# A change to a kernel

A Trainium2 kernel in Tile. Each change is traced through the code before it is run; then its result is given, and at the end why.

## The inputs

From the reference program:

~~~python
D_MODEL = 1024
BATCH = 1
SEQ = 1024
DEPTH = 1
HEAD_DIM = 64
N_HEADS_DIL = 8
N_HEADS_SB = 8
D_DIL = N_HEADS_DIL * HEAD_DIM
D_SB = N_HEADS_SB * HEAD_DIM
D_MIX = D_DIL + D_SB
DILATION_PATTERNS = ((128, 1), (512, 4), (2048, 16))
SB_BLOCK = 128
N_GROUPS = 4
EXPERTS_PER_GROUP = 8
N_EXPERTS = N_GROUPS * EXPERTS_PER_GROUP
TOP_K = 2
D_FF_EXPERT = D_MODEL // 2
MOE_BLOCK = 128
NORM_EPS = 1e-6
kernel_name = "hymba_dilated_stickbreak_hmoe_block"
_drawn_inputs = setup_inputs
def setup_inputs(seed: int = 0) -> dict:
    key = jax.random.key(seed)
    ks = jax.random.split(key, 16)
    d = D_MODEL
    def nrm(k, shape, std):
        return jax.random.normal(k, shape, jnp.float32) * std
    return {
        "x": nrm(ks[0], (BATCH, SEQ, d), 1.0),
        "c": nrm(ks[1], (BATCH, d), 1.0),
        "w_ada": nrm(ks[2], (DEPTH, d, 6 * d), 0.5 * d ** -0.5),
        "b_ada": nrm(ks[3], (DEPTH, 6 * d), 0.02),
        "g_mix": 1.0 + nrm(ks[4], (DEPTH, d), 0.02),
        "w_in": nrm(ks[5], (DEPTH, d, 3 * D_MIX), d ** -0.5),
        "g_dil_out": 1.0 + nrm(ks[6], (DEPTH, D_DIL), 0.02),
        "g_sb_out": 1.0 + nrm(ks[7], (DEPTH, D_SB), 0.02),
        "w_out": nrm(ks[8], (DEPTH, D_MIX, d), D_MIX ** -0.5),
        "g_ffn": 1.0 + nrm(ks[9], (DEPTH, d), 0.02),
        "w_group": nrm(ks[10], (DEPTH, d, N_GROUPS), d ** -0.5),
        "w_expert": nrm(ks[11], (DEPTH, d, N_EXPERTS), d ** -0.5),
        "w_gate": nrm(ks[12], (DEPTH, N_EXPERTS, d, D_FF_EXPERT), d ** -0.5),
        "w_up": nrm(ks[13], (DEPTH, N_EXPERTS, d, D_FF_EXPERT), d ** -0.5),
        "w_down": nrm(ks[14], (DEPTH, N_EXPERTS, D_FF_EXPERT, d), D_FF_EXPERT ** -0.5),
        "g_final": 1.0 + nrm(ks[15], (d,), 0.02),
    }
def setup_inputs(seed=0):
    import zlib
    import numpy as np
    out = dict(_drawn_inputs(seed))
    spreads = {}
    factors = {'g_mix': 6.093, 'g_dil_out': 8.0, 'g_sb_out': 8.0, 'g_ffn': 6.319, 'g_final': 2.863}
    for name, (base, spread) in spreads.items():
        noise = np.random.default_rng([zlib.crc32(name.encode()), seed]).standard_normal(out[name].shape)
        drawn = base * np.exp(spread * noise) if base else spread * noise
        out[name] = __import__('jax').numpy.asarray(drawn.astype(out[name].dtype))
    for name, factor in factors.items():
        out[name] = (out[name] * factor).astype(out[name].dtype)
    return out
~~~

## The kernel

This version passes the check below. Parts that the changes do not touch are left out, as marked.

~~~python
import numpy as np
import concourse.bass as bass
import concourse.bacc as bacc
import concourse.tile as tile
from concourse import mybir
from concourse.bass_utils import run_bass_kernel_spmd
F32 = mybir.dt.float32
F32R = mybir.dt.float32r
BF16 = mybir.dt.bfloat16
I32 = mybir.dt.int32
U32 = mybir.dt.uint32
AF = mybir.ActivationFunctionType
ALU = mybir.AluOpType
AX = mybir.AxisListType
PSUM = bass.MemoryType.PSUM
DRAM = bass.MemoryType.DRAM
T = 1024
D = 1024
KT = 8
NE = 32
CAP = 96
CAPS = 64
NF = 4
SMALL = tuple(range(NF + 1, NE, 2))
EPS = 1e-6
NSLOT = 49
BIG = 1.0e30
EMPTY = 4095.0
L7 = 3
WG = [1.3, 1.6, 1.3, 1.4, 1.0, 1.0, 1.2, 1.0]
DEF = 0
ORD = ['qabupt', 'qabupt', 'qabupt', 'qabupt', 'qabutp', 'qabutp', 'qabuputu', 'qabutp']
ADAS = [[0, 11, 2, 3], [1, 11, 4, 3], [2, 11, 2, 3]]
BI = 10
LAG = 2
OSP = 18
RP, RU = 6, 0
PO = 1
PO2 = 22
LDS = [6, 6, 11, 14, 18, 22, 28, 33, 33, 34]
PACE = 14
TZ, DZ = 2, 3
NG, NP = 12, 3
W2 = [0, 0]
W3 = [2, 3]
SK = 7
WT = 8
TM = "VVAAAAAA"
P2 = 2
LOADS0 = "10 w0 00 w1 11 01 w2 12 02 13 03 w3 14 04 15 05 16 06 17 07"
LO = 'GGGV'
M1 = "V"
VP = 5
VE = 'AVVAAVVV'
UT = 1
UF = [1, 1, 1, 1, 1, 1, 0.98, 0.91]
GE = 'GGGG'
QS = "AS"
TAIL = "s3 s4 s5 r0-3 o0 y o1 g3-6 o2 s6 s7 x o3 o4 g6-9 o5 o6 o7 o8"
XA, TA, DA = 6, 4, 5
LLX = 34
LT = 0
NT = 0
PLO = ()
class Units:
    def __init__(self, items=()):
        self.items = [i if isinstance(i, tuple) else (i, 1, None) for i in items]
        self.total = sum(i[1] for i in self.items)
        self.spent = 0
    def upto(self, frac):
        while self.items and self.spent + self.items[0][1] / 2 <= frac * self.total:
            fn, cost, ready = self.items[0]
            if ready is not None and not ready():
                return
            self.items.pop(0)
            self.spent += cost
            fn()
    def take(self, n):
        for _ in range(n):
            fn, cost, _ = self.items.pop(0)
            self.spent += cost
            fn()
    def rest(self):
        self.take(len(self.items))
def build(nc, tc, I, out, cap=CAP):
    from contextlib import ExitStack
    ctx = ExitStack()
    pool = lambda name, bufs, **kw: ctx.enter_context(tc.tile_pool(name=name, bufs=bufs, **kw))
    pool("pad", 1).tile([128, 32], F32, name="pad")
    up = pool("u", NSLOT)
    cp = pool("const", 1)
# ... lines 92 to 95 left out
    V, A, G, PE = nc.vector, nc.scalar, nc.gpsimd, nc.tensor
    E_ = dict(S=nc.sync, A=A, G=G, V=V)
    QA, QH = (E_[c] for c in QS)
    GATE = [0]
    def load(dst, src):
        d = nc.sync.dma_start(dst, src)
        if not GATE[0]:
            return
        queue_after(d, act_now())
    def act_now():
        return next(i for i in reversed(nc.cur_bb.bb.instructions) if i.engine == mybir.EngineType.Activation)
    def queue_after(d, ins):
        tc.add_manual_dep(d.ins, ins.name, mybir.DependencyInfo(
            mybir.DependencyClass.Sync, mybir.DependencyReason.DATA), reason="order of transfers")
    def slot(name, dt=F32):
        return up.tile([128, D], dt, name=name, tag="u")
    def bank(name, shape=(128, 512)):
        return pB.tile(list(shape), F32, name=name, tag="b")
    def wide(name):
        return pS.tile([128, 1024], F32, name=name, tag="S")
    def f32(ap):
        return ap.bitcast(F32)
    ident = cp.tile([128, 128], F32, name="ident")
    identb = cp.tile([128, 128], BF16, name="identb")
    negb = cp.tile([128, 128], BF16, name="negb")
    trib = cp.tile([128, 128], BF16, name="trib")
    onesb = cp.tile([128, 128], BF16, name="onesb")
    ones = cp.tile([128, 128], F32, name="ones")
    iot = cp.tile([128, max(NE, cap)], F32, name="iot")
    tid = cp.tile([128, KT], F32, name="tid")
    cols = cp.tile([128, 80], F32, name="cols")
    wr = cp.tile([128, KT, 36], F32, name="wr")
    zc = cp.tile([128, 36], F32, name="zc")
    eps = cp.tile([128, 1], F32, name="eps")
# ... lines 130 to 132 left out
    modc = cp.tile([128, 48], F32, name="modc")
    amix = cp.tile([128, KT], F32, name="amix")
    affn = cp.tile([128, KT], F32, name="affn")
# ... lines 136 to 138 left out
    def rsqrt(dst, ss, n, scale, eng=V):
        t = sp.tile([128, 4, n], F32, name="rs", tag="rs%d" % n)
        v, h, u, q = (t[:, i] for i in range(4))
        eng.tensor_scalar(v, ss, scale, EPS, op0=ALU.mult, op1=ALU.add)
        eng.tensor_scalar(q.bitcast(I32), v.bitcast(I32), -0.5, 1597463007.0, op0=ALU.mult, op1=ALU.add)
        eng.tensor_scalar(h, v, -0.5, None, op0=ALU.mult)
        for i in range(3):
            o = dst if i == 2 else q
            if n == 1:
                eng.tensor_scalar(u, q, q, h, op0=ALU.mult, op1=ALU.mult)
                eng.tensor_scalar(o, u, 1.5, q, op0=ALU.add, op1=ALU.mult)
            else:
                eng.tensor_mul(u, q, q)
                eng.tensor_mul(u, u, h)
                if eng is V:
                    eng.scalar_tensor_tensor(o, u, 1.5, q, op0=ALU.add, op1=ALU.mult)
                else:
                    eng.tensor_scalar(u, u, 1.5, None, op0=ALU.add)
                    eng.tensor_mul(o, u, q)
# ... lines 158 to 169 left out
    def ada(v, k):
        w = slot(f"wada{v}_{k}")
        r = v * 1024 + k * 128
        load(w, I["w_adaT"][r:r + 128, :])
        return w
    def ada_red(w, v, k):
        V.tensor_tensor_reduce(w, w, sc, op0=ALU.mult, op1=ALU.add, scale=1.0, scalar=0.0,
                               accum_out=modc[:, v * 8 + k:v * 8 + k + 1])
    def load_wqk(i):
        raw = slot(f"wqk{i}")
        load(raw, I["wqk"][i])
        return raw
    def load_wv(m, s):
        raw = slot(f"wv{m}_{s}")
        load(raw, I["wv"][m, :, s * 1024:(s + 1) * 1024])
        return raw
# ... lines 186 to 193 left out
    def gain(k):
        ada_red(wa[1, k], 1, k)
        V.tensor_add(mod3[:, 1, k:k + 1], mod3[:, 1, k:k + 1], bad3[:, 1, k:k + 1])
        V.scalar_tensor_tensor(amix[:, k:k + 1], modc[:, 8 + k:9 + k], 1.0, g_mix[:, k:k + 1],
                               op0=ALU.add, op1=ALU.mult)
    def shift(k):
        ada_red(wa[0, k], 0, k)
        V.tensor_add(mod3[:, 0, k:k + 1], mod3[:, 0, k:k + 1], bad3[:, 0, k:k + 1])
    def mod_k(k):
        ada_red(wa[1, k], 1, k)
        ada_red(wa[0, k], 0, k)
        V.tensor_add(mod3[:, 0:2, k], mod3[:, 0:2, k], bad3[:, 0:2, k])
        V.scalar_tensor_tensor(amix[:, k:k + 1], modc[:, 8 + k:9 + k], 1.0, g_mix[:, k:k + 1],
                               op0=ALU.add, op1=ALU.mult)
# ... lines 208 to 212 left out
    rx = cp.tile([128, KT], F32, name="rx")
    dgs = slot("dgs")
    Rps = {}
    def warm(n):
        if n:
            scr = bank("scr")
            for _ in range(n * 4):
                PE.matmul(scr[:, 0:128], onesb, onesb, start=True, stop=True)
    def add_sq(h, ks):
        c = halves[h]
        for k in ks:
            A.activation(sq[k][:, c], xT[k][:, c], AF.Square)
            if k:
                V.tensor_add(sq[0][:, c], sq[0][:, c], sq[k][:, c])
    def sums(h):
        ssx = bank(f"ssx{h}", (128, 4))
        for tt in range(4):
            j = 4 * h + tt
            PE.matmul(ssx[:, tt:tt + 1], sq[0][:, j * 128:(j + 1) * 128], ones[:, 0:1], start=True, stop=True)
        warm(W2[h])
        return ssx
    def over_rows(h, eng):
        Rps[h] = bank(f"Rps{h}")
        for tt in range(4 * h, 4 * h + 4):
            dg = dgs[:, tt * 128:(tt + 1) * 128]
            if eng is A or tt % 2:
                A.activation(dg, ident, AF.Copy, scale=rx[:, tt:tt + 1])
            else:
                V.tensor_scalar_mul(dg, ident, rx[:, tt:tt + 1])
            PE.matmul(Rps[h][:, (tt - 4 * h) * 128:(tt - 4 * h + 1) * 128], ones, dg, start=True, stop=True)
        warm(W3[h])
    add_sq(0, range(KT))
    ss0 = cp.tile([128, 4], F32, name="ss0")
    ps = sums(0)
# ... lines 247 to 254 left out
    def w0_split(i):
        hi, lo = slot(f"w0_{i}h", F32R), slot(f"w0_{i}l", F32R)
        A.activation(hi, wraw[i], AF.Copy)
        E_[LO[i]].tensor_sub(lo, wraw[i], f32(hi))
        wsp[i] = [w.rearrange("p (k c) -> p k c", k=KT if i < 2 else 4) for w in (hi, lo)]
# ... lines 260 to 267 left out
    acc = dp.tile([T, D], F32, name="acc")
    rows = dp.tile([1, 1024], F32, name="rows")
# ... lines 270 to 272 left out
        def fetch(v, k):
            st[v, k] = ada(v, k)
        def red(v, k):
            ada_red(st[v, k], v, k)
# ... lines 277 to 279 left out
        def fin():
            V.tensor_add(modc[:, 16:48], modc[:, 16:48], b_ada[:, 16:48])
            V.scalar_tensor_tensor(affn, modc[:, 32:40], 1.0, g_ffn, op0=ALU.add, op1=ALU.mult)
            nc.sync.dma_start(rows[0].rearrange("(k p) -> p k", p=128), modc[:, 16:24])
        def router():
            sh = slot("shb")
            V.tensor_copy(sh.rearrange("p (k t) -> p k t", k=KT),
                          modc[:, 24:32].unsqueeze(2).broadcast_to([128, KT, 128]))
            ps = bank("zc", (128, 36))
            for k in range(KT):
                PE.matmul(ps, sh[:, k * 128:(k + 1) * 128], wr[:, k, :], start=(k == 0), stop=(k == KT - 1))
            V.tensor_copy(zc, ps)
            V.tensor_mul(wr, wr, affn.unsqueeze(2).broadcast_to([128, KT, 36]))
# ... lines 293 to 295 left out
    def split(raw, name, hi=A, lo=V):
        h = slot(name + "h", F32R)
        l = slot(name + "l", F32R)
        (A.copy if hi is A else hi.tensor_copy)(h, raw)
        lo.tensor_sub(l, raw, f32(h))
        return h, l
    QK, evacs = {}, []
    def flush():
        for fn in evacs:
            fn()
        evacs.clear()
    def qk_alloc(p, which):
        if which == 0:
            QK[p] = dict(sa=slot(f"sa{p}", F32R), sb=slot(f"sb{p}", F32R))
        else:
            QK[p].update({n: slot(f"{n}{p}", F32R) for n in ("ka", "kb", "la", "lb")})
            G.memset(f32(QK[p]["la"][64:128]), 0.0)
            G.memset(f32(QK[p]["lb"][0:64]), 0.0)
# ... lines 314 to 329 left out
        def fetch(which):
            st["raw", which] = load_wqk(2 * p + which)
        def prep(which):
            hi, lo = split(st.pop(("raw", which)), f"w{which}{p}")
            st[which] = (hi.rearrange("p (k c) -> p k c", k=KT), lo.rearrange("p (k c) -> p k c", k=KT))
# ... lines 335 to 355 left out
    VV = {}
    def v_alloc(m):
        for p in (2 * m, 2 * m + 1):
            VV[p] = slot(f"v{p}").rearrange("p (t c) -> p t c", t=KT)
    def v_units(m):
        st = {}
        def fetch():
            for s in (0, 1):
                st["raw", s] = load_wv(m, s)
        def prep():
            for s in (0, 1):
                hi, lo = split(st.pop(("raw", s)), f"wv{m}_{s}", hi=V)
                st["h", s] = hi.rearrange("p (k c) -> p k c", k=4)
                st["l", s] = lo.rearrange("p (k c) -> p k c", k=4)
# ... lines 370 to 385 left out
    oT_dram = dp.tile([4, 128, 4, 256], F32, name="oT_dram")
# ... lines 387 to 389 left out
    S, P, PT = {}, {}, {}
    def info(s):
        p, i = divmod(s, 16)
        if p == KT - 1:
            return p, 2 * (3 - i // 4) + i % 4 // 2, i % 2, False
        return p, i // 2, i % 2, p < 4
    def load_bias(p):
        for hd in (0, 1):
            Bt[p, hd] = slot(f"B{p}_{hd}")
            load(Bt[p, hd], I["bias"][2 * p + hd])
    def qk(s_):
        p, qb, hd, dil = info(s_)
        t = QK[p]
        L = T - 128 * qb
# ... lines 404 to 416 left out
    def soft_a(s_):
        p, qb, hd, dil = info(s_)
        L = T - 128 * qb
# ... lines 420 to 422 left out
        if dil:
            e = e[:, :L]
            st = sp.tile([128, 4], F32, name=f"st{s_}", tag="st", bufs=4)
# ... lines 426 to 434 left out
    def soft_b(s_):
        p, qb, hd, dil = info(s_)
        L = T - 128 * qb
        b, k = P[s_]
        if dil:
            V.reciprocal(k[:, 3:4], k[:, 2:3])
            V.tensor_scalar_mul(b[:, :L], b[:, :L], k[:, 3:4])
        else:
            V.tensor_tensor_scan(k[:, :L], k[:, :L], k[:, :L], 1.0, op0=ALU.mult, op1=ALU.bypass)
            V.tensor_mul(b[:, 1:L], b[:, 1:L], k[:, 0:L - 1])
# ... lines 445 to 466 left out
        ps = bank(f"o{p}_{g}", (128, 256))
# ... lines 468 to 490 left out
    def squares(p, g, src):
        grp = p // 4
        if p % 4 == 0 and grp not in osum:
            osum[grp] = slot(f"osum{grp}").rearrange("p (g q) -> p g q", g=4)
        if p % 4 == 0:
            G.tensor_mul(osum[grp][:, g], src, src)
        else:
            sq = sp.tile([128, 256], F32, name=f"osq{p}_{g}", tag="osq", bufs=1)
            G.tensor_mul(sq, src, src)
            G.tensor_add(osum[grp][:, g], osum[grp][:, g], sq)
    for grp in (0, 1):
        r_out[grp] = cp.tile([128, KT], F32, name=f"r_out{grp}")
    def norm_tiles(grp, t0, t1):
        ss = bank(f"sso{grp}_{t0}", (128, KT))
        for tt in range(t0, t1):
            PE.matmul(ss[:, tt:tt + 1], osum[grp][:, tt // 2, tt % 2 * 128:tt % 2 * 128 + 128], ones[:, 0:1],
                      start=True, stop=True)
        rsqrt(r_out[grp][:, t0:t1], ss[:, t0:t1], t1 - t0, 1.0 / 512)
    bc = {}
    WO, OS, X1 = {}, {}, {}
    def load_bc(i, name):
        bc[name] = slot("bc_" + name)
        load(bc[name], rows[i:i + 1, :].broadcast_to([128, 1024]))
    def spread_row(name, col, eng):
        t = bc[name] = slot("bc_" + name)
        for h in (0, 1):
            ps = bank(f"bc_{name}{h}")
            for k in range(4 * h, 4 * h + 4):
                c = slice(k * 128, k * 128 + 128)
                if eng is A:
                    A.activation(t[:, c], ident, AF.Copy, scale=col[:, k:k + 1])
                else:
                    eng.tensor_scalar(t[:, c], ident, col[:, k:k + 1], None, op0=ALU.mult)
                PE.matmul(ps[:, c.start - h * 512:c.stop - h * 512], ones, t[:, c], start=True, stop=True)
            A.activation(t[:, h * 512:h * 512 + 512], ps, AF.Copy)
    def load_wo(k):
        WO[k] = slot(f"wo{k}")
        load(WO[k], I["w_out"][k * 128:(k + 1) * 128, :])
    def gate_wo(k, eng):
        eng.tensor_mul(WO[k], WO[k], bc["gate"])
    def split_wo(k):
        raw = WO[k]
        hi, lo = WO[k] = (slot(f"wo{k}h", F32R), slot(f"wo{k}l", F32R))
        A.activation(hi, raw, AF.Copy, scale=g_out[:, k:k + 1])
        return lambda: V.scalar_tensor_tensor(lo, raw, g_out[:, k:k + 1], f32(hi), op0=ALU.mult, op1=ALU.subtract)
    OS = {}
    def load_o(g):
        OT["d", g] = slot(f"oTr{g}").rearrange("p (i q) -> p i q", i=4)
        load(OT["d", g], oT_dram[g])
    def split_o(grp, g, raw, part=slice(0, 4)):
        if (grp, g) not in OS:
            OS[grp, g] = tuple(slot(f"o{grp}{g}{n}", F32R).rearrange("p (i q) -> p i q", i=4) for n in "hl")
        hi, lo = OS[grp, g]
        A.activation(hi[:, part], raw[:, part], AF.Copy)
        return lambda: V.tensor_sub(lo[:, part], raw[:, part], f32(hi[:, part]))
    def load_x1(tt, src):
        X1[tt] = slot(f"x1_{tt}")
        load(X1[tt], src[tt * 128:tt * 128 + 128, :])
# ... lines 549 to 564 left out
    def x1_store(tt):
        nc.sync.dma_start(acc[tt * 128:tt * 128 + 128, :], X1.pop(tt))
    TL = [6, 7, 4, 5, 2, 3, 0, 1]
    def out_units():
# ... lines 569 to 571 left out
        def start():
            GATE[0] = 1
            load_bc(0, "gate")
            load_wo(0)
            load_wo(1)
            load_o(3)
        def start2():
            load_wo(2)
            load_wo(3)
            load_o(2)
            for tt in TL[:2]:
                load_x1(tt, I["x"])
        def wsplit(k):
            low["w", k] = split_wo(k)
        def osplit(g):
            low["o", g] = split_o(0, g, OT.pop(("d", g)))
        put(start)
        put(start2)
# ... lines 590 to 592 left out
        put(lambda: (wsplit(0), gate_wo(2, E_[GE[2]])), 1)
        put(lambda: (low.pop(("o", 3))(), low.pop(("w", 0))(), wsplit(1), gate_wo(3, E_[GE[3]])), 1)
        put(lambda: (low.pop(("w", 1))(), wsplit(2)), 1)
        put(lambda: (low.pop(("w", 2))(), wsplit(3)), 1)
        put(lambda: low.pop(("w", 3))())
        for n, tt in enumerate(TL):
            k, g = 4 + n // 2, tt // 2
# ... lines 600 to 611 left out
            if n % 2 == 0:
                if g > 0:
                    put(lambda g=g: low.pop(("o", g - 1))())
                if k > 4:
                    put(lambda k=k: low.pop(("w", k - 1))())
            else:
                put(lambda k=k: wsplit(k))
            put(lambda t=tt: x1_store(t))
        put(lambda: low.pop(("w", 7))())
        return us
    x1d = dp.tile([T, D], F32, name="x1d")
    csum = cp.tile([128, NE], BF16, name="csum")
    extA = cp.tile([128, KT, 5], F32, name="extA")
    rkA = cp.tile([128, KT, 2], F32, name="rkA")
    ptab = cp.tile([128, 65], F32, name="ptab")
    permi = cp.tile([1, NE], I32, name="permi")
    lsP = cp.tile([cap, NE], I32, name="lsP")
    capx = cp.tile([32, 128], F32, name="capx")
    lacc = cp.tile([cap, 3 * NE], F32, name="lacc")
    ls = cp.tile([cap, NE], I32, name="ls")
    wlP = cp.tile([cap, 2 * NE], F32, name="wlP")
    r2A = cp.tile([128, KT], F32, name="r2A")
    zzs = [cp.tile([128, 40], F32, name=f"zz_{i}") for i in (0, 1)]
    G.memset(csum, 0.0)
    G.memset(lacc[:, 0:NE], EMPTY)
    G.memset(lacc[:, NE:3 * NE], 0.0)
    for t8 in zzs:
        G.memset(t8, -BIG)
    R = {}
    def small(tt, shape, name, dt=F32, **kw):
        return sp.tile([128] + list(shape), dt, name=f"{name}{tt}", tag=name, **kw)
    def section(tt):
        i = TL.index(tt) % 3
        if ("room", i // 2) not in R:
            R["room", i // 2] = slot(f"room{i // 2}")
        return R["room", i // 2][:, i % 2 * 512:i % 2 * 512 + 512]
    def route0(tt):
        x1 = X1[tt]
        x1T = R[tt]
        X1.pop(tt)
        for x in (0, 1):
            tp = bank(f"x1p{tt}_{x}")
            for i in range(4):
                k = 4 * x + i
                PE.transpose(tp[:, i * 128:(i + 1) * 128], x1[:, k * 128:(k + 1) * 128], ident)
            A.activation(x1T[:, x * 512:(x + 1) * 512], tp, AF.Copy)
    def logits(tt):
        x1T = R[tt]
        lt = bank(f"lt{tt}", (36, 128))
        for k in range(KT):
            PE.matmul(lt, wr[:, k, :], x1T[:, k * 128:(k + 1) * 128], start=(k == 0), stop=(k == KT - 1))
        lts = x1T[:36, 0:128]
        A.activation(lts, lt, AF.Copy)
        R[tt] = lts
    def route1(tt):
        z = lambda *a, **k: small(tt, *a, **k)
        lp = bank(f"lg{tt}", (128, 36))
        PE.transpose(lp, R[tt], ident[:36, :36])
        zz = zzs[tt % 2]
        V.scalar_tensor_tensor(zz[:, 0:36], lp, r2A[:, tt:tt + 1], zc, op0=ALU.mult, op1=ALU.add)
        yield
        mg, ig, igf = z([8], "mg"), z([8], "ig", U32), z([1], "igf")
        V.max(out=mg, in_=zz[:, 32:40])
# ... lines 675 to 687 left out
        V.max(out=me, in_=lge)
# ... lines 689 to 695 left out
        o1, o2, cc = at[:, 192:192 + NE], at[:, 224:224 + NE], z([NE], "cc", BF16)
# ... lines 697 to 703 left out
    def exps(tt):
        r = R[tt]
        r["sg"], r["e2"] = small(tt, [1], "sg"), small(tt, [1], "e2")
        A.activation(r["dg"], r["dg"], AF.Exp, accum_out=r["sg"])
        A.activation(r["e2"], r["me"][:, 0:1], AF.Exp, bias=r["me"][:, 1:2], scale=-1.0)
    def route2(tt, before=()):
        r = R[tt]
        o1, o2, cc = r["o1"], r["o2"], r["cc"]
        rp = bank(f"rk{tt}", (128, NE))
        PE.matmul(rp, trib, cc, start=True, stop=False)
        for t in before:
            PE.matmul(rp, onesb, R[t]["cc"], start=False, stop=False)
        PE.matmul(rp, onesb, csum, start=False, stop=True)
# ... lines 717 to 721 left out
        yield
        for c, o in enumerate((o1, o2)):
            V.tensor_tensor_reduce(j1, o, rp, op0=ALU.mult, op1=ALU.add, scale=1.0, scalar=0.0,
                                   accum_out=rk[:, c:c + 1])
        yield
        for c in (0, 1):
            V.tensor_scalar(at[c], iot[:, 0:cap], rk[:, c:c + 1], None, op0=ALU.is_equal)
        yield
        for c in (0, 1):
            o = (o1, o2)[c]
            A.activation(ow[c][:, 0:NE], o, AF.Copy, scale=tid[:, tt:tt + 1])
            A.activation(ow[c][:, 2 * NE:3 * NE], o, AF.Copy, scale=r2A[:, tt:tt + 1])
        r["at"] = at
    def count(tt):
        V.tensor_add(csum, csum, R[tt]["cc"])
    def lists(*tts):
        lp = bank(f"ls{tts[0]}", (cap, 3 * NE))
        ms = [(R[tt]["at"][c], R[tt]["ow"][c]) for tt in tts for c in (0, 1)]
        for n, (a, o) in enumerate(ms):
            PE.matmul(lp, a, o, start=(n == 0), stop=(n == len(ms) - 1))
        if TL[-1] in tts:
            V.tensor_add(ls, lacc[:, 0:NE], lp[:, 0:NE])
        V.tensor_add(lacc, lacc, lp)
    def route3(tt):
        r = R[tt]
        sg, e2, ext = r["sg"], r["e2"], r["ext"]
        den = small(tt, [1], "den")
        V.scalar_tensor_tensor(den, e2, 1.0, sg, op0=ALU.add, op1=ALU.mult)
        yield
        V.reciprocal(ext[:, 0:1], den)
        yield
        V.tensor_mul(ext[:, 1:2], ext[:, 0:1], e2)
        yield
        for c in (0, 1):
            A.activation(r["ow"][c][:, NE:2 * NE], r[("o1", "o2")[c]], AF.Copy, scale=ext[:, c:c + 1])
    def run(*gens):
        from itertools import zip_longest
        for _ in zip_longest(*gens):
            pass
    def places():
        pl = slot("pl")
        t = pl[:32]
        key, lsT, pm, eb = t[:, 0:32], t[:, 32:32 + 3 * cap], t[:, 320:352], t[:, 352:480]
        kc, rank, cp_ = t[:, 480:481], t[:, 481:482], t[:, 482:483]
        c1, c2, c3 = bank("pl1", (128, 64)), bank("pl2", (128, 512)), bank("pl3", (128, 128))
        PE.matmul(c1[:32, 0:32], onesb[:, 0:32], csum, start=True, stop=True)
        PE.matmul(c1[:32, 32:33], csum, onesb[:, 0:1], start=True, stop=True)
        for i in range(3):
            PE.transpose(c2[:32, i * cap:i * cap + cap], lacc[:, i * NE:i * NE + NE], ident[:cap, :cap])
        V.scalar_tensor_tensor(key, c1[:32, 0:32], 32.0, ptab[:32, 32:64], op0=ALU.mult, op1=ALU.add)
        V.scalar_tensor_tensor(kc, c1[:32, 32:33], 32.0, ptab[:32, 64:65], op0=ALU.mult, op1=ALU.add)
        A.activation(lsT, c2[:32, 0:3 * cap], AF.Copy)
        V.tensor_scalar(key, key, kc, None, op0=ALU.is_lt)
        V.reduce_sum(rank, key, axis=AX.X)
        V.tensor_scalar(pm, ptab[:32, 0:32], rank, None, op0=ALU.is_equal)
        V.tensor_scalar(eb, ones[:32], tid[:32, 0:1], EMPTY, op0=ALU.mult, op1=ALU.add)
        PE.matmul(c3[:, 0:32], eb, pm, start=True, stop=True)
        for i in range(3):
            PE.matmul(c3[:cap, 32 + 32 * i:64 + 32 * i], lsT[:, i * cap:i * cap + cap], pm, start=True, stop=True)
        V.tensor_copy(permi, c3[0:1, 0:32])
        V.tensor_copy(lsP, c3[:cap, 32:64])
        V.tensor_copy(wlP, c3[:cap, 64:128])
        V.tensor_scalar(cp_, rank, float(len(SMALL)), float(cap - CAPS), op0=ALU.is_ge, op1=ALU.mult)
        V.tensor_scalar(capx, ones[:32], cp_, float(CAPS), op0=ALU.mult, op1=ALU.add)
    SS2 = {}
    def norm2(tt):
        c = slice(tt * 128, tt * 128 + 128)
        x1 = X1[tt]
        R[tt] = slot(f"x1T_{tt}")
        ss2 = SS2[tt] = sp.tile([128, 2], F32, name=f"ss2_{tt}", tag="ss2")
        QH.dma_start(x1d[c, :], x1)
        for h in (0, 1):
            n = slice(h * 512, h * 512 + 512)
            A.activation(R[tt][:, n], x1[:, n], AF.Square, accum_out=ss2[:, h:h + 1])
        QA.dma_start(acc[c, :], x1)
    def norm2r(tt):
        ss2 = SS2.pop(tt)
        G.tensor_add(ss2[:, 0:1], ss2[:, 0:1], ss2[:, 1:2])
        rsqrt(r2A[:, tt:tt + 1], ss2[:, 0:1], 1, 1.0 / D, G)
    EW, XE, ST, EREG = {}, {}, {}, {}
    capof = lambda e: CAPS if e in SMALL else cap
    listof = lambda e: (ls if e < NF else lsP)[:capof(e), e:e + 1]
    fetched = []
    order = [("G", 0, k) for k in range(KT)]
    order.insert(XA, ("X", 1, 0))
    for e in range(NE):
# ... lines 808 to 811 left out
        order += nxt[:ta] + [("T", e, 0)] + nxt[ta:da] + [("D", e, f) for f in range(4)] + [("Y", e, 0)] + nxt[da:]
    wseq = [o for o in order if o[0] in "GD"]
    wpos = {o: n for n, o in enumerate(wseq)}
    loaded, after = [0], [None]
    def load_to(n):
        while loaded[0] < min(n, len(wseq)):
            kind, e, i = wseq[loaded[0]]
            c = i if kind == "G" else KT + i
            w = slot(f"ew{e}_{c}")
            cc = slice(c * 1024, (c + 1) * 1024)
            if e < NF:
                src = I["we"][e, :, cc]
            else:
                if i == 0 and kind == "G":
                    EREG[e] = nc.sync.value_load(permi[0:1, e:e + 1], min_val=0, max_val=NE - 1)
                src = I["we"][bass.ds(EREG[e], 1), :, cc].rearrange("o p c -> (o p) c")
            d = nc.sync.dma_start(w, src)
            if after[0] is None:
                queue_after(d, act_now())
                if len(fetched) >= PACE:
                    queue_after(d, fetched[-PACE])
                fetched.append(d.ins)
            else:
                queue_after(d, after[0])
                if loaded[0] >= len(wseq) - NG:
                    queue_after(d, fetched[-NP])
                fetched.append(d.ins)
            EW[kind, e, i] = w
            loaded[0] += 1
    def alloc_x():
        for e in range(3):
            XE[e] = slot(f"xe{e}")
            G.memset(XE[e][:cap], 0.0)
    def end_units():
        p0 = lambda f: (f, 0, None)
        us = [p0(lambda: (load_x1(TL[0], acc), load_x1(TL[1], acc)))]
        def spread(us, mark, to):
            m = len(us) - mark
            for j in range(m, 0, -1):
                us.insert(mark + j, p0(lambda c=held[0] + (to - held[0]) * j // m: load_to(c)))
            held[0] = to
        held = [0]
        for n in range(KT + 1):
            mark = len(us)
            def put(f, d, cost=0):
                if 0 <= n - d < KT:
                    us.append((lambda t=TL[n - d]: f(t), cost, None))
# ... lines 859 to 861 left out
            if 1 < n + 1 < KT:
                us.append(p0(lambda t=TL[n + 1]: load_x1(t, acc)))
            if n < KT:
                put(lambda t: run(route3(t)), 3)
# ... lines 866 to 873 left out
            else:
                t, u, w = TL[-1], TL[-2], TL[-3]
                us += [p0(f) for f in (
                    lambda: norm2r(t), lambda: route0(t), lambda: run(route1(u), route3(w)), lambda: exps(u),
                    lambda: logits(t), lambda: (run(route2(u)), count(u)), lambda: run(route3(u)),
                    lambda: run(route1(t)), lambda: exps(t), lambda: lists(w, u),
                    lambda: run(route2(t)), lambda: run(route3(t)), lambda: lists(t), lambda: count(t))]
                us.insert(mark, p0(alloc_x))
            spread(us, mark, LOADS[n])
        us.append(p0(lambda: load_to(LOADS[KT + 1])))
        return us
    LOADS = LDS
# ... lines 886 to 892 left out
    for n, (p, fetch, prep, ms) in enumerate(seq):
        items = list(ms)
        h = len(items) // 2
        if n + 1 < len(seq):
            items.insert(h, seq[n + 1][2])
        if n + 2 < len(seq):
            items.insert(1, seq[n + 2][1])
        work[p] += items
    def v_first(k, tt):
        wh, wl = (w[:, k % 4] for w in wsp[2 + k // 4])
        c = slice(tt * 128, tt * 128 + 128)
        ps = pb[tt // 2][:, (tt % 2) * 256:(tt % 2) * 256 + 256]
        PE.matmul(ps, hh[k][:, c], wh, start=(k == 0 and tt % 2 == 0), stop=False)
        PE.matmul(ps, hh[k][:, c], wl, start=False, stop=False)
        PE.matmul(ps, hl[k][:, c], wh, start=False, stop=(k == KT - 1 and tt % 2 == 1))
# ... lines 908 to 955 left out
        for tt in range(VP):
            v_first(k, tt)
    for tt in range(VP, KT):
# ... lines 959 to 968 left out
    OSPLIT = OSP
# ... lines 970 to 980 left out
    G.iota(iot, pattern=[[1, max(NE, cap)]], base=0, channel_multiplier=0, allow_small_or_imprecise_dtypes=True)
    G.iota(tid, pattern=[[128, KT]], base=-int(EMPTY), channel_multiplier=1, allow_small_or_imprecise_dtypes=True)
    v_alloc(0)
    def v_evac(i):
        for p in (0, 1):
            (A.copy if VE[2 * i + p] == "A" else V.tensor_copy)(
                VV[p][:, 2 * i:2 * i + 2], pb[i].rearrange("p (t c) -> p t c", t=2)[:, :, p * 128:p * 128 + 128])
# ... lines 988 to 997 left out
    NS = 128
    pend, last, fresh, late = list(range(NS)), [], set(), []
# ... lines 1000 to 1044 left out
        last = todo
# ... lines 1046 to 1049 left out
    def load_x(e):
        g = G.indirect_dma_start(out=XE[e % 3][:capof(e)], out_offset=None, in_=x1d[:],
                                 in_offset=bass.IndirectOffsetOnAxis(ap=listof(e), axis=0),
                                 bounds_check=T - 1, oob_is_err=False)
        if e == 1:
            after[0] = g.ins
    def scale_x(e):
        xe, c = XE[e % 3], capof(e)
        r2 = (lacc[:, 2 * NE:] if e < NF else wlP[:, NE:])[:c, e:e + 1]
        if e:
            A.activation(xe[:c], xe[:c], AF.Copy, scale=r2)
        else:
            A.activation(xe[:c, 0:384], xe[:c, 0:384], AF.Copy, scale=r2)
            V.tensor_scalar(xe[:c, 384:1024], xe[:c, 384:1024], r2, None, op0=ALU.mult)
    def affine(k, dst, src):
        if k % 2:
            V.tensor_scalar(dst, src, affn[:, k:k + 1], modc[:, 24 + k:25 + k], op0=ALU.mult, op1=ALU.add)
        else:
            A.activation(dst, src, AF.Identity, scale=affn[:, k:k + 1], bias=modc[:, 24 + k:25 + k])
    def xpose(e):
        xe, c = XE[e % 3], capof(e)
        wl = lacc[:, NE:3 * NE] if e < NF else wlP
        st = ST[e] = dict(wt=wl[:c, e:e + 1],
                          x=slot(f"xs{e}")[:, :KT * c].rearrange("p (k t) -> p k t", k=KT))
        n = 512 // c // 4 * 4
        for k0 in range(0, KT, n):
            tp = bank(f"xp{e}_{k0}", (128, n, c))
            for k in range(k0, k0 + n):
                PE.transpose(tp[:, k - k0, :], xe[:c, k * 128:(k + 1) * 128], ident[:c, :c])
            for k in range(k0, k0 + n):
                affine(k, st["x"][:, k], tp[:, k - k0, :])
    def products(ps, a, e, kind, i, n):
        w = EW[kind, e, i]
        for h in (0, 1):
            PE.matmul(ps[h * 64:h * 64 + 64, 0:512], a[:, i, 0:64], w[:, h * 512:h * 512 + 512],
                      start=(i == 0), stop=(i == n - 1))
        if i % 4 == 3:
            for j in range(i - 3, i + 1):
                w = EW.pop((kind, e, j))
                for h in (0, 1) if e not in SMALL else ():
                    r = 64 * (j % 2) + 32 * h
                    PE.matmul(ps[r:r + 32, 512:1024], a[:, j, 64:96], w[:, h * 512:h * 512 + 512],
                              start=(j < 2), stop=(j >= n - 2))
    def others(t, ps):
        A.activation(t, ps[64:128, 512:1024], AF.Copy)
        V.tensor_add(t, t, ps[0:64, 512:1024])
    def gate_up(e, k):
        st, c = ST[e], capof(e)
        if k == 0:
            st["gu"] = wide(f"gu{e}")
        ps = st["gu"]
        products(ps, st["x"], e, "G", k, KT)
# ... lines 1102 to 1114 left out
    def act_t(e):
        st, c = ST[e], capof(e)
        act = st.pop("act")
        tp = bank(f"ap{e}", (128, 4, c))
        for f in range(4):
            PE.transpose(tp[:, f, :], act[:c, f * 128:(f + 1) * 128], ident[:c, :c])
        st["a"] = slot(f"at{e}")[:, 0:4 * c].rearrange("p (k t) -> p k t", k=4)
        A.activation(st["a"], tp, AF.Copy)
    def down(e, f):
        st = ST[e]
        if f == 0:
            st["y"] = wide(f"y{e}")
        products(st["y"], st["a"], e, "D", f, 4)
    def finish(e):
        st, c = ST.pop(e), capof(e)
        ps = st["y"]
        ys = slot(f"ys{e}")
        g = bc["gate2"]
        halves = [(slice(h * 512, h * 512 + 512), h) for h in (0, 1)]
        for n, h in halves:
            r = slice(h * 64, h * 64 + 64)
            V.tensor_mul(ys[0:64, n], ps[r, 0:512], g[r, n])
        if c > 64:
            t = slot(f"yt{e}")[0:64, 0:512]
            others(t, ps)
            for n, h in halves:
                r = slice(h * 32, h * 32 + 32)
                V.tensor_mul(ys[64:96, n], t[r], g[r, n])
        if e == NE - 1:
            ST["last"] = ys
        else:
            add_rows(e, ys)
        if e == NE - 2:
            f_load()
    def add_rows(e, ys):
        G.indirect_dma_start(out=acc[:], out_offset=bass.IndirectOffsetOnAxis(ap=listof(e), axis=0),
                             in_=ys[:capof(e)], in_offset=None, bounds_check=T - 1, oob_is_err=False,
                             compute_op=ALU.add)
    ssf = cp.tile([128, KT + 1], F32, name="ssf")
    rf = cp.tile([128, KT + 1], F32, name="rf")
    G.memset(ssf, 1.0)
    FX, FY = [], {}
    def f_load():
        load_to(len(wseq))
        for tt in range(KT):
            x = slot(f"fx{tt}")
            nc.sync.dma_start(x, acc[tt * 128:tt * 128 + 128, :])
            FX.append(x)
        G.indirect_dma_start(out=XL[:CAPS], out_offset=None, in_=acc[:],
                             in_offset=bass.IndirectOffsetOnAxis(ap=listof(NE - 1), axis=0),
                             bounds_check=T - 1, oob_is_err=False)
    def f_square(tt, x, n=128):
        FY[tt] = slot(f"fy{tt}")
        A.activation(FY[tt][:n], x[:n], AF.Square, accum_out=ssf[:n, tt:tt + 1])
    def f_out(tt):
        y = FY.pop(tt)
        if tt < KT:
            V.scalar_tensor_tensor(y, FX[tt], rf[:, tt:tt + 1], bc["final"], op0=ALU.mult, op1=ALU.mult)
            nc.sync.dma_start(out[tt * 128:tt * 128 + 128, :], y)
        else:
            V.scalar_tensor_tensor(y[:CAPS], XL[:CAPS], rf[:CAPS, tt:tt + 1], bc["final"][:CAPS],
                                   op0=ALU.mult, op1=ALU.mult)
            G.indirect_dma_start(out=out[:], out_offset=bass.IndirectOffsetOnAxis(ap=listof(NE - 1), axis=0),
                                 in_=y[:CAPS], in_offset=None, bounds_check=T - 1, oob_is_err=False)
    LL = LLX
    load_x(0)
    load_x(1)
    load_x(2)
    places()
    spread_row("gate2", modc[:, 40:48], A)
    warm(WT)
    scale_x(0)
    xpose(0)
    scale_x(1)
    for o in order:
        kind, e, i = o
        if kind in "GD":
            load_to(max(loaded[0], wpos[o] + LL - wpos[o] * LT // len(wseq)))
        if kind == "G":
            gate_up(e, i)
        elif kind == "X":
            xpose(e)
            if e + 1 < NE:
                scale_x(e + 1)
            if e + 2 < NE:
                load_x(e + 2)
        elif kind == "T":
            act_t(e)
        elif kind == "D":
            down(e, i)
        elif kind == "Y" and e < NE - 1:
            finish(e)
        if o == ("G", NE - 2, 4):
            spread_row("final", cols[:, 72:80], G)
            XL = slot("xlast")
            G.memset(XL[:CAPS], 0.0)
        if e == NE - 1 and kind == "D" and i:
            f_square(i - 1, FX[i - 1])
    def xl_add():
        V.tensor_add(XL[:CAPS], XL[:CAPS], ST["last"][:CAPS])
        f_square(KT, XL, CAPS)
    sq_ = lambda tt: f_square(tt, FX[tt])
    rs_ = lambda a, b, eng=V: rsqrt(rf[:, a:b], ssf[:, a:b], b - a, 1.0 / D, eng)
    for st in TAIL.split():
        k, a = st[0], [int(x) for x in st[1:].split("-") if x]
        if k == "y":
            finish(NE - 1)
        elif k == "s":
            sq_(a[0])
        elif k == "x":
            xl_add()
        elif k == "o":
            f_out(a[0])
        elif k in "rg":
            rs_(*a, eng=V if k == "r" else G)
    cnt = bank("cnt", (128, 2, NE))
    PE.matmul(cnt[:, 0], onesb, csum, start=True, stop=True)
    PE.matmul(cnt[:, 1], capx, ident[:32, :32], start=True, stop=True)
    cape = cp.tile([128, NE], F32, name="cape")
    cmax = cp.tile([128, 1], F32, name="cmax")
    cmi = cp.tile([128, 1], I32, name="cmi")
    V.tensor_copy(cape, cnt[:, 1])
    over = sp.tile([128, NE], F32, name="over", tag="over", bufs=1)
    V.tensor_sub(over, cnt[:, 0], cape)
    V.reduce_max(cmax, over, axis=AX.X)
    V.tensor_scalar(cmi, cmax, 0.0, None, op0=ALU.max)
    wovd = dp.tile([128, NE, KT], F32, name="wovd")
    rv = nc.values_load(cmi[0:1, 0:1], min_val=0, max_val=T)
    with tc.If(rv > 0):
        add_rows(NE - 1, ST.pop("last"))
        wov = slot("wov")[:, 0:NE * KT].rearrange("p (e t) -> p e t", e=NE)
        wk = slot("wk")
        for tt in range(KT):
            for c in (0, 1):
                o, j, ov = wk[:, 0:32], wk[:, 32:64], wk[:, 64:65]
                V.tensor_scalar(o, iot[:, 0:NE], extA[:, tt, 3 + c:4 + c], None, op0=ALU.is_equal)
                V.tensor_tensor_reduce(j, o, cape, op0=ALU.mult, op1=ALU.add, scale=1.0, scalar=0.0, accum_out=ov)
                V.tensor_scalar(ov, ov, rkA[:, tt, c:c + 1], extA[:, tt, c:c + 1], op0=ALU.is_le, op1=ALU.mult)
                if c:
                    V.scalar_tensor_tensor(wov[:, :, tt], o, ov, wov[:, :, tt], op0=ALU.mult, op1=ALU.add)
                else:
                    V.tensor_scalar(wov[:, :, tt], o, ov, None, op0=ALU.mult)
        nc.sync.dma_start(wovd, wov)
        with tc.For_i(0, NE, 1) as e:
            ow = [slot(f"ow{c}") for c in range(12)]
            for c in range(12):
                nc.sync.dma_start(ow[c], I["we"][bass.ds(e, 1), :, c * 1024:(c + 1) * 1024].rearrange("o p c -> (o p) c"))
            wc = sp.tile([128, KT], F32, name="wc")
            nc.sync.dma_start(wc, wovd[:, bass.ds(e, 1), :].rearrange("p o t -> p (o t)"))
            work2 = [[slot(f"o{n}{i}") for n in ("x", "xt", "act", "ys", "ac")] for i in (0, 1)]
            for tt in range(KT):
                c = slice(tt * 128, tt * 128 + 128)
# ... lines 1267 to 1269 left out
                for s in (0, 1):
                    tp = bank(f"oxp{tt}_{s}")
                    for k in range(4 * s, 4 * s + 4):
                        PE.transpose(tp[:, k % 4 * 128:k % 4 * 128 + 128], x[:, k * 128:(k + 1) * 128], ident)
                    for k in range(4 * s, 4 * s + 4):
                        affine(k, xt[:, k * 128:(k + 1) * 128], tp[:, k % 4 * 128:k % 4 * 128 + 128])
                ps = wide(f"ogu{tt}")
                for k in range(KT):
                    for o in (0, 512):
# ... lines 1279 to 1281 left out
                V.tensor_mul(act[:, 0:512], act[:, 0:512], ps[:, 512:1024])
                tp = bank(f"oap{tt}")
                for f in range(4):
                    PE.transpose(tp[:, f * 128:(f + 1) * 128], act[:, f * 128:(f + 1) * 128], ident)
                V.tensor_copy(act[:, 512:1024], tp)
                py = wide(f"oy{tt}")
                for f in range(4):
                    for o in (0, 512):
                        PE.matmul(py[:, o:o + 512], act[:, 512 + f * 128:512 + (f + 1) * 128],
                                  ow[8 + f][:, o:o + 512], start=(f == 0), stop=(f == 3))
                V.scalar_tensor_tensor(y, py, wc[:, tt:tt + 1], bc["gate2"], op0=ALU.mult, op1=ALU.mult)
                nc.sync.dma_start(a, acc[c, :])
                V.tensor_add(a, a, y)
                nc.sync.dma_start(acc[c, :], a)
        fx = []
        for tt in range(KT):
            x = slot(f"ofx{tt}")
            nc.sync.dma_start(x, acc[tt * 128:tt * 128 + 128, :])
            fx.append(x)
        for tt in range(KT):
            x = fx[tt]
            y = slot(f"ofy{tt}")
            ss = sp.tile([128, 2], F32, name=f"ssf_{tt}", tag="ssf")
            A.activation(y, x, AF.Square, accum_out=ss[:, 0:1])
            rsqrt(ss[:, 1:2], ss[:, 0:1], 1, 1.0 / D)
            V.scalar_tensor_tensor(y, x, ss[:, 1:2], bc["final"], op0=ALU.mult, op1=ALU.mult)
# ... lines 1308 to 1311 left out
    mult = ((d >= 0) & (d <= 128)).astype(np.int64)
# ... lines 1313 to 1331 left out
        ident=np.eye(128, dtype=np.float32),
# ... lines 1333 to 1364 left out
def kernel(**inputs):
    arrays = layout(**inputs)
    nc = bacc.Bacc("TRN2", target_bir_lowering=False, num_devices=1)
    I = {k: nc.dram_tensor(k, v.shape, mybir.dt.from_np(v.dtype), kind="ExternalInput").ap()
         for k, v in arrays.items()}
    out = nc.dram_tensor("out", (T, D), F32, kind="ExternalOutput").ap()
    with tile.TileContext(nc) as tc:
        with tc.manual_schedule():
            build(nc, tc, I, out)
    r = run_bass_kernel_spmd(nc, [arrays], core_ids=[0])
    o = np.asarray(r.results[0]["out"])
    return np.ascontiguousarray(o[::-1]).reshape(1, T, D)
~~~

## The check

Each version is built for the chip and then run in the instruction-level simulator with its race detector on. The run must end, and the outputs must be finite and agree with the reference within bounds. A version can fail by a data race, a semaphore race, a deadlock, NaN or inf, wrong values, a read of memory that it has not written, or a refusal by the build. The simulator fills memory that was never written with NaN and refuses most reads of bytes that still belong to an earlier tile. Tile gives a tile its slot at its first write; tiles of one tag take their slots in the order in which the code first writes them, while other ready work may be reordered; a deadlock over slots is found when the kernel is built.

## Change 1, to the kernel above

~~~diff
--- before.py
+++ after.py
@@ -21,7 +21,7 @@
 CAP = 96
 CAPS = 64
 NF = 4
-SMALL = tuple(range(NF + 1, NE, 2))
+SMALL = tuple(range(NF + 1, NE - 3, 2)) + (NE - 2, NE - 1)
 EPS = 1e-6
 NSLOT = 49
 BIG = 1.0e30
@@ -40,7 +40,6 @@
 LDS = [6, 6, 11, 14, 18, 22, 28, 33, 33, 34]
 PACE = 14
 TZ, DZ = 2, 3
-NG, NP = 12, 3
 W2 = [0, 0]
 W3 = [2, 3]
 SK = 7
@@ -56,7 +55,7 @@
 UF = [1, 1, 1, 1, 1, 1, 0.98, 0.91]
 GE = 'GGGG'
 QS = "AS"
-TAIL = "s3 s4 s5 r0-3 o0 y o1 g3-6 o2 s6 s7 x o3 o4 g6-9 o5 o6 o7 o8"
+TAIL = "y s3 r0-3 o0 x s4 o1 s5 s6 o2 s7 o3 r4-9 o4 o5 o6 o7 o8"
 XA, TA, DA = 6, 4, 5
 LLX = 34
 LT = 0
@@ -626,6 +625,8 @@
     ptab = cp.tile([128, 65], F32, name="ptab")
     permi = cp.tile([1, NE], I32, name="permi")
     lsP = cp.tile([cap, NE], I32, name="lsP")
+    lsL = cp.tile([128, 1], I32, name="lsL")
+    lsLf = cp.tile([128, 1], F32, name="lsLf")
     capx = cp.tile([32, 128], F32, name="capx")
     lacc = cp.tile([cap, 3 * NE], F32, name="lacc")
     ls = cp.tile([cap, NE], I32, name="ls")
@@ -778,9 +779,14 @@
         PE.matmul(c3[:, 0:32], eb, pm, start=True, stop=True)
         for i in range(3):
             PE.matmul(c3[:cap, 32 + 32 * i:64 + 32 * i], lsT[:, i * cap:i * cap + cap], pm, start=True, stop=True)
+        for i in (0, 1):
+            PE.matmul(c1[i * 64:i * 64 + 64, 40:41], lsT[:, 0:64], pm[:, NE - 2 + i:NE - 1 + i],
+                      start=True, stop=True)
         V.tensor_copy(permi, c3[0:1, 0:32])
         V.tensor_copy(lsP, c3[:cap, 32:64])
         V.tensor_copy(wlP, c3[:cap, 64:128])
+        V.tensor_copy(lsL, c1[:, 40:41])
+        V.tensor_copy(lsLf, c1[:, 40:41])
         V.tensor_scalar(cp_, rank, float(len(SMALL)), float(cap - CAPS), op0=ALU.is_ge, op1=ALU.mult)
         V.tensor_scalar(capx, ones[:32], cp_, float(CAPS), op0=ALU.mult, op1=ALU.add)
     SS2 = {}
@@ -833,8 +839,6 @@
                 fetched.append(d.ins)
             else:
                 queue_after(d, after[0])
-                if loaded[0] >= len(wseq) - NG:
-                    queue_after(d, fetched[-NP])
                 fetched.append(d.ins)
             EW[kind, e, i] = w
             loaded[0] += 1
@@ -1128,23 +1132,22 @@
     def finish(e):
         st, c = ST.pop(e), capof(e)
         ps = st["y"]
-        ys = slot(f"ys{e}")
+        p0 = 64 if e == NE - 1 else 0
+        ys = YL if e >= NE - 2 else slot(f"ys{e}")
         g = bc["gate2"]
         halves = [(slice(h * 512, h * 512 + 512), h) for h in (0, 1)]
         for n, h in halves:
             r = slice(h * 64, h * 64 + 64)
-            V.tensor_mul(ys[0:64, n], ps[r, 0:512], g[r, n])
+            V.tensor_mul(ys[p0:p0 + 64, n], ps[r, 0:512], g[r, n])
         if c > 64:
             t = slot(f"yt{e}")[0:64, 0:512]
             others(t, ps)
             for n, h in halves:
                 r = slice(h * 32, h * 32 + 32)
                 V.tensor_mul(ys[64:96, n], t[r], g[r, n])
-        if e == NE - 1:
-            ST["last"] = ys
-        else:
+        if e < NE - 2:
             add_rows(e, ys)
-        if e == NE - 2:
+        if e == NE - 3:
             f_load()
     def add_rows(e, ys):
         G.indirect_dma_start(out=acc[:], out_offset=bass.IndirectOffsetOnAxis(ap=listof(e), axis=0),
@@ -1152,6 +1155,7 @@
                              compute_op=ALU.add)
     ssf = cp.tile([128, KT + 1], F32, name="ssf")
     rf = cp.tile([128, KT + 1], F32, name="rf")
+    rows_l = bass.IndirectOffsetOnAxis(ap=lsL[:, 0:1], axis=0)
     G.memset(ssf, 1.0)
     FX, FY = [], {}
     def f_load():
@@ -1160,22 +1164,20 @@
             x = slot(f"fx{tt}")
             nc.sync.dma_start(x, acc[tt * 128:tt * 128 + 128, :])
             FX.append(x)
-        G.indirect_dma_start(out=XL[:CAPS], out_offset=None, in_=acc[:],
-                             in_offset=bass.IndirectOffsetOnAxis(ap=listof(NE - 1), axis=0),
+        G.indirect_dma_start(out=XL, out_offset=None, in_=acc[:], in_offset=rows_l,
                              bounds_check=T - 1, oob_is_err=False)
-    def f_square(tt, x, n=128):
+    def f_square(tt, x):
         FY[tt] = slot(f"fy{tt}")
-        A.activation(FY[tt][:n], x[:n], AF.Square, accum_out=ssf[:n, tt:tt + 1])
+        A.activation(FY[tt], x, AF.Square, accum_out=ssf[:, tt:tt + 1])
     def f_out(tt):
         y = FY.pop(tt)
+        V.scalar_tensor_tensor(y, FX[tt] if tt < KT else XL, rf[:, tt:tt + 1], bc["final"],
+                               op0=ALU.mult, op1=ALU.mult)
         if tt < KT:
-            V.scalar_tensor_tensor(y, FX[tt], rf[:, tt:tt + 1], bc["final"], op0=ALU.mult, op1=ALU.mult)
             nc.sync.dma_start(out[tt * 128:tt * 128 + 128, :], y)
         else:
-            V.scalar_tensor_tensor(y[:CAPS], XL[:CAPS], rf[:CAPS, tt:tt + 1], bc["final"][:CAPS],
-                                   op0=ALU.mult, op1=ALU.mult)
-            G.indirect_dma_start(out=out[:], out_offset=bass.IndirectOffsetOnAxis(ap=listof(NE - 1), axis=0),
-                                 in_=y[:CAPS], in_offset=None, bounds_check=T - 1, oob_is_err=False)
+            G.indirect_dma_start(out=out[:], out_offset=rows_l, in_=y, in_offset=None,
+                                 bounds_check=T - 1, oob_is_err=False)
     LL = LLX
     load_x(0)
     load_x(1)
@@ -1204,15 +1206,23 @@
             down(e, i)
         elif kind == "Y" and e < NE - 1:
             finish(e)
-        if o == ("G", NE - 2, 4):
+        if o == ("G", NE - 3, 4):
             spread_row("final", cols[:, 72:80], G)
-            XL = slot("xlast")
-            G.memset(XL[:CAPS], 0.0)
+            XL, YL = slot("xlast"), slot("ylast")
+            ML = slot("same")[:, 0:128]
+            G.memset(XL, 0.0)
+            A.activation(ML, ident, AF.Copy, scale=lsLf)
+            mp = bank("same", (128, 128))
+            PE.matmul(mp, ones, ML, start=True, stop=True)
+            V.tensor_scalar(ML, mp, lsLf, None, op0=ALU.is_equal)
         if e == NE - 1 and kind == "D" and i:
             f_square(i - 1, FX[i - 1])
     def xl_add():
-        V.tensor_add(XL[:CAPS], XL[:CAPS], ST["last"][:CAPS])
-        f_square(KT, XL, CAPS)
+        xp = wide("xla")
+        for h in (0, 1):
+            PE.matmul(xp[:, h * 512:h * 512 + 512], ML, YL[:, h * 512:h * 512 + 512], start=True, stop=True)
+        V.tensor_add(XL, XL, xp)
+        f_square(KT, XL)
     sq_ = lambda tt: f_square(tt, FX[tt])
     rs_ = lambda a, b, eng=V: rsqrt(rf[:, a:b], ssf[:, a:b], b - a, 1.0 / D, eng)
     for st in TAIL.split():
@@ -1241,7 +1251,8 @@
     wovd = dp.tile([128, NE, KT], F32, name="wovd")
     rv = nc.values_load(cmi[0:1, 0:1], min_val=0, max_val=T)
     with tc.If(rv > 0):
-        add_rows(NE - 1, ST.pop("last"))
+        add_rows(NE - 2, YL)
+        add_rows(NE - 1, YL[64:128])
         wov = slot("wov")[:, 0:NE * KT].rearrange("p (e t) -> p e t", e=NE)
         wk = slot("wk")
         for tt in range(KT):
~~~

### Trace

**Step 1. The diff in order.**
- `SMALL` becomes 5, 7, ..., 27 plus 30, 31. Expert position 29 becomes large and 30 small.
- `NG, NP` are removed, with the matching `queue_after(d, fetched[-NP])` in `load_to`.
- `TAIL` is a new order of squares, roots and outputs over `ssf`, `rf`, `FY`.
- New const tiles `lsL` (I32) and `lsLf` (F32), both [128, 1].
- `places`: two matmuls into column 40 of bank `c1`, and two copies out of it.
- `finish`: `YL` serves 30 (partitions 0-63) and 31 (64-127); `add_rows` stops at 28 and 29; `f_load` moves to 29.
- `rows_l` is the offset for a 128-row gather and scatter; `f_square` and `f_out` use all 128 partitions.
- At `("G", NE - 3, 4)`: `XL`, `YL`, `ML` (tag "u") and a bank `same`.
- `xl_add`: two matmuls through a `wide` tile.
- The overflow branch adds positions 30 and 31 from the halves of `YL`.

**Step 2. Does `SMALL` keep its count?** Before: 5 to 31 step 2, 14 entries. After: `range(5, 29, 2)` gives 12, plus 2, again 14. `float(len(SMALL))` in `cp_` is unchanged. The table `ptab`, which maps ranks to positions, is made in left-out lines; those lines are not guessed at.

**Step 3. The removed wait.** `queue_after(d, fetched[-NP])` held each of the last 12 weight loads behind an earlier one. No increment belonged to it alone, and the `queue_after(d, after[0])` stays. Each weight tile's own dependencies are tracked, so this is pacing only.

**Step 4. `lsL` in `places`.** `c1[i * 64:i * 64 + 64, 40:41]` takes `lsT[:, 0:64]` (K=32, M=64) against `pm[:, 30+i]` (N=1). Output starts are partitions 0 and 64, legal column tiles. The start flag clears written-bits, not data, by the Trainium skill's PSUM page, and columns 0-32 were read for `key` and `kc` before `pm` existed. All 128 rows of column 40 are written before the two copies. Values are token indices, or 4095 for empties, against ones and zeros. The int32 and fp32 conversions leave such integers intact. Both copies have one PSUM input each. Closed.

**Step 5. Slots at the new allocation point.** `wseq` has 384 entries; its end is G30_0-4 at 356-360, D29 at 361-364, G30_5-7 at 365-367, G31_0-2 at 368-370, D30 at 371-374, G31_3-7 at 375-379, D31 at 380-383. G29_4 is 348, D28 is 349-352. At D28_1, `load_to(384)`: weights 348-383 live, 36. Add two `XE`, gate2, final, `XL`, `ML`, xs29, at28: 44. `YL` is first written at Y30, so it adds nothing here. 44 is under 49.

At Y29, 19 unread weights remain plus G30_4 held: 20. Add 8 `fx`, 3 `XE`, 2 rows, `XL`, `ML`, xs30, ys29, yt29: 37. `load_to(len(wseq))` finds nothing left to load. No slot cycle appears in the printed lines.

**Step 6. `ML`.** The activation gives diag(lsLf); `ones` times it puts lsLf[q] in every row of `mp`; `is_equal` with lsLf[p] gives 1 where two rows name the same token. The matrix is symmetric, so `lhsT` needs no transpose. `ML` is read by the matmul and then overwritten by V, an order Tile tracks. Empty rows match one another and sum finite rows of `YL`; their index 4095 exceeds `T - 1`, so they are skipped.

**Step 7. `YL` is complete before `xl_add`?** `finish(30)` writes 0:64, both column halves; `finish(31)`, run by `y`, writes 64:128. `x` comes after `y`. Both inputs of each multiply start at the same partition, one in PSUM and one in SBUF. `xp` spans two banks, one per matmul of 512 columns. `V.tensor_add(XL, XL, xp)` has one PSUM input. Closed.

**Step 8. One token in both 30 and 31.** The gather fetches its `acc` row twice; both rows add the same sum. The scatter names the row twice. The DMA page of the Trainium skill warns that a repeated row keeps one writer's data; columns p and p' of `ML` are equal, so both writers carry the same data. Without accumulate this closes. The tiled stores of `out` precede `o8` in code, and Tile orders the overlap.

**Step 9. Does `f_load` miss contributions?** It follows `add_rows(29)`. Tokens of 30 and 31 are stale in `FX`, but `o8` rewrites precisely those rows. In the overflow branch `add_rows(NE - 1, YL[64:128])` takes 64 rows, matching `listof`. Closed.

**Step 10. The tail by hand.** In the main loop D31_1, D31_2, D31_3 run `f_square(0)`, `(1)`, `(2)`. Then:
- `y`: finish 31.
- `s3`: ssf column 3.
- `r0-3`: `a = [0, 3]`, so `rsqrt(rf[:, 0:3], ssf[:, 0:3], 3, ...)`. Columns 0, 1, 2 of `rf`; the end is exclusive.
- `o0`: reads rf 0, written.
- `x`: ssf 8 and `FY[8]`.
- `s4`, `o1`: rf 1 written.
- `s5`, `s6`, `o2`: rf 2 written.
- `s7`.
- `o3`: `rf[:, tt:tt + 1]` is `rf[:, 3:4]`. Who wrote it?

Does `s3` standing before `r0-3` make the range include 3? `rs_ = lambda a, b` slices `rf[:, a:b]` with `b - a` columns, so 3 is outside.

**Step 11. Is column 3 written anywhere else?** `r4-9` writes columns 4 to 8 and stands after `o3`. The old string had `r0-3`, `g3-6`, `g6-9`, which cover 0-8 without a gap; the new pair leaves 3 out. `rf = cp.tile([128, KT + 1], ...)` has no memset; `G.memset(ssf, 1.0)` covers only `ssf`. The const pool gives `rf` its own bytes. So `V.scalar_tensor_tensor(y, FX[3], rf[:, 3:4], ...)` takes a per-partition scalar nobody wrote, on every schedule and for every input.

**Step 12. The remaining tail.** `o4` to `o8` follow `r4-9`; ssf 4-8 come from s4-s7 and `x`. Each `FY` is made before its pop. No other gap.

**Step 13. Weighing.** Steps 2 to 9 leave no certain fault in the printed lines. Step 11 is certain: output tile 3 is scaled by a never-written column. The forecast is a refused read of unwritten memory at `o3`; NaN in rows 384-511 of `out` would only be its consequence.

Verdict before the run: it reads memory that it has not written, or goes out of bounds (chance of passing: 3 in 100).

### Result

The version read memory that it had not written, or went out of bounds.

~~~text
RuntimeError: Attempt to read data for sbuf tensor rf_6911 (id: 883) accessed memory that's uninitialized
~~~

## Trying a fix

Step 11 found it: the message's tensor `rf_6911` (id: 883) is `rf`, and `o3` reads column 3, between `r0-3` and `r4-9`. A repair must write that column before `o3`. `s3` already precedes the first range, so `r0-4` closes the only gap and keeps the new order.

~~~diff
--- before.py
+++ after.py
@@ -56,5 +56,5 @@
 GE = 'GGGG'
 QS = "AS"
-TAIL = "y s3 r0-3 o0 x s4 o1 s5 s6 o2 s7 o3 r4-9 o4 o5 o6 o7 o8"
+TAIL = "y s3 r0-4 o0 x s4 o1 s5 s6 o2 s7 o3 r4-9 o4 o5 o6 o7 o8"
 XA, TA, DA = 6, 4, 5
 LLX = 34
~~~

Columns 0 to 3 of `ssf` are ready when `r0-4` runs, and the ranges now cover columns 0 to 8 before each `f_out`. The scratch tile grows from 12 to 16 floats per partition under tag `rs4`. The first fault may hide a later one: the 128-row scatter with repeated tokens or the left-out `ptab` rows for the moved positions. The trace argues against the former, so a pass is likely. Chance of passing: 86 in 100.

The patched version passed the check.

The pass confirms that every `rf` column is now written before its output in the simulator; the patched version was not run on a chip. It does not show whether the checked inputs put one token in both positions 30 and 31, or enter the overflow branch. The patch cures the fault and keeps the change. `o0` now depends on `s3` through `r0-4`. No other range needs mending.

## Why change 1 failed

The deciding rule comes from the code: `rs_` slices `rf[:, a:b]` and `ssf[:, a:b]`, so the second number of a range in `TAIL` is exclusive, and where the next range starts above that number, the columns between are written by neither.

By the code a chip would be harmed too (not run): `o3` would scale token tile 3 by whatever bytes `rf` held. Only rows that `o8` or the overflow branch rewrites could come out right. Before change 1, `r0-3`, `g3-6`, `g6-9` met without a gap.

The trace in hindsight. The forecast was right. Step 10 decided it by expanding `r0-3` as an exclusive slice, and step 11 closed it by finding no other writer of column 3.

Step 5 miscounts: for Y29 it gives "37", but its own list, 20 + 8 + 3 + 2 + 1 + 1 + 1 + 1 + 1, makes 38, still under 49; and that list is itself too long, since G30_4 belongs to a small expert and is not read again, and only one `XE` is still to be read at Y29. Step 5 also rests on the left-out lines that build `order`, so its positions assume how `ta` and `da` are set there.

The first result settles that the program was built. The patched version, which differs only in `TAIL`, passed, so the slots and the `ML` sum hold in the simulator for the checked inputs. The repeated scatter rows rest on step 8's argument unless those inputs contain such a token. No second fault was named.

To carry over. When a schedule string that is parsed into slices is rewritten, expand every range with its exclusive end and check that the ranges together cover each column before the step that reads it.
